# A change to a kernel

A Trainium2 kernel in raw Bass. Each change is traced through the code before it is run; then its result is given, and at the end why.

## The inputs

From the reference program:

~~~python
D_MODEL = 1024
BATCH = 1
SEQ = 256
DEPTH = 2
DEC_BATCH = 8
DEC_SEQ = 1
PAST_LEN = 1024
PAGE_SIZE = 128
BRANCH_W = D_MODEL // 2
HEAD_DIM = 64
ROPE_THETA = 500000.0
EPS = 1e-6
NEG = -1e30
FORCE = 1e9
Q_BLOCK = 128
HG_HEADS = 4
HG_K = BRANCH_W // HG_HEADS
HG_V = BRANCH_W // HG_HEADS
HG_CHUNK = 64
DSA_HEADS = BRANCH_W // HEAD_DIM
DSA_KV_HEADS = 2
IDX_HEADS = 8
IDX_DIM = 64
DSA_TOPK = 256
NSA_HEADS = BRANCH_W // HEAD_DIM
NSA_KV_HEADS = 2
CMP_BLOCK = 32
CMP_STRIDE = 16
CMP_HIDDEN = HEAD_DIM
SEL_BLOCK = 64
SEL_TOPN = 16
WINDOW = 512
DSA_KV_W = DSA_KV_HEADS * HEAD_DIM
NSA_KV_W = NSA_KV_HEADS * HEAD_DIM
IN_SPLITS = (
    HG_HEADS * HG_K, HG_HEADS * HG_K, HG_HEADS * HG_V, BRANCH_W,
    DSA_HEADS * HEAD_DIM, DSA_KV_W, DSA_KV_W, IDX_HEADS * IDX_DIM, IDX_DIM, IDX_HEADS, BRANCH_W,
    NSA_HEADS * HEAD_DIM, NSA_KV_W, NSA_KV_W, NSA_KV_W, NSA_KV_W, NSA_KV_W, NSA_KV_W, NSA_HEADS * 3, BRANCH_W,
    D_MODEL, D_MODEL, D_MODEL,
)
def setup_inputs(seed: int = 0) -> dict:
    key = jax.random.key(seed)
    ks = jax.random.split(key, 20)
    nrm = lambda k, shape, scale: scale * jax.random.normal(k, shape, jnp.float32)
    n_pages = PAST_LEN // PAGE_SIZE
    n_used = DEC_BATCH * n_pages
    n_phys = n_used + (n_used + 3) // 4
    page_table = jax.random.permutation(ks[2], n_phys)[:n_used].reshape(DEC_BATCH, n_pages).astype(jnp.int32)
    wc = min(WINDOW, PAST_LEN)
    return {
        'x_prompt': nrm(ks[0], (BATCH, SEQ, D_MODEL), 1.0),
        'x_sample': nrm(ks[1], (DEC_BATCH, DEC_SEQ, D_MODEL), 1.0),
        'cache_kv': nrm(ks[3], (DEPTH, n_phys, PAGE_SIZE, CACHE_W), 1.0),
        'page_table': page_table,
        'state_win': nrm(ks[4], (DEPTH, DEC_BATCH, wc, WIN_W), 1.0),
        'state_hgrn': nrm(ks[5], (DEPTH, DEC_BATCH, HG_HEADS, HG_K, HG_V), 0.3),
        'norm_g': 1.0 + nrm(ks[6], (DEPTH, D_MODEL), 0.02),
        'w_in': nrm(ks[7], (DEPTH, D_MODEL, IN_COLS), D_MODEL ** -0.5),
        'hgrn_lb_logits': nrm(ks[8], (DEPTH, HG_HEADS * HG_K), 0.5),
        'hgrn_onorm_g': 1.0 + nrm(ks[9], (DEPTH, HG_HEADS * HG_V), 0.02),
        'dsa_qk_norm_g': 1.0 + nrm(ks[10], (DEPTH, 2, HEAD_DIM), 0.02),
        'dsa_idx_k_norm_g': 1.0 + nrm(ks[11], (DEPTH, IDX_DIM), 0.02),
        'nsa_qk_norm_g': 1.0 + nrm(ks[12], (DEPTH, 4, HEAD_DIM), 0.02),
        'nsa_cmp_pe': nrm(ks[13], (DEPTH, 2, CMP_BLOCK, HEAD_DIM), 0.1),
        'nsa_cmp_w1': nrm(ks[14], (DEPTH, 2, CMP_BLOCK * HEAD_DIM, CMP_HIDDEN), (CMP_BLOCK * HEAD_DIM) ** -0.5),
        'nsa_cmp_b1': nrm(ks[15], (DEPTH, 2, CMP_HIDDEN), 0.01),
        'nsa_cmp_w2': nrm(ks[16], (DEPTH, 2, CMP_HIDDEN, HEAD_DIM), CMP_HIDDEN ** -0.5),
        'w_branch': nrm(ks[17], (DEPTH, 3, BRANCH_W, D_MODEL), BRANCH_W ** -0.5),
        'w_out': nrm(ks[18], (DEPTH, D_MODEL, D_MODEL), D_MODEL ** -0.5),
    }
def setup_inputs(seed=0):
    import zlib
    import numpy as np
    out = dict(_drawn_inputs(seed))
    spreads = {}
    factors = {'hgrn_onorm_g': 5.776,
     'dsa_qk_norm_g': 7.088,
     'dsa_idx_k_norm_g': 6.094,
     'nsa_qk_norm_g': 4.405,
     'nsa_cmp_pe': 5.228,
     'nsa_cmp_b1': 43.758}
    for name, (base, spread) in spreads.items():
        noise = np.random.default_rng([zlib.crc32(name.encode()), seed]).standard_normal(out[name].shape)
        drawn = base * np.exp(spread * noise) if base else spread * noise
        out[name] = jnp.asarray(drawn.astype(out[name].dtype))
    for name, factor in factors.items():
        out[name] = (out[name] * factor).astype(out[name].dtype)
    return out
~~~

## The kernel

This version passes the check below. Parts that the changes do not touch are left out, as marked.

~~~python
import numpy as np
import concourse.bass as bass
from concourse import mybir
from contextlib import ExitStack
F32 = mybir.dt.float32
I32 = mybir.dt.int32
ALU = mybir.AluOpType
ACT = mybir.ActivationFunctionType
AXX = mybir.AxisListType.X
D = 1024
LP = 256
NS = 8
LT = LP + NS
DEPTH = 2
# ... lines 15 to 18 left out
HD = 64
NH = 8
KD = D // 128
TOPK_P, TOPK_S = 64, 256
CB, CS = 32, 16
# ... lines 24 to 28 left out
CW = 832
# ... lines 30 to 34 left out
ST = CS // 2
# ... lines 36 to 39 left out
C_NQ, C_NCK, C_NSK, C_NWK, C_NBG, C_NG, C_MA = 3912, 4424, 4680, 4936, 5192, 5216, 5728
# ... lines 41 to 43 left out
def _pair(name, col, z, g, kind="T"):
# ... lines 45 to 66 left out
PAIRS = ("iq", "dq", "nq", "g1", "g2")
GROUPS = {"iq": (Z_IQ, 4, False, None), "k": (Z_IK, 5, True, [2, 1, 4, 5, 6]),
          "dq": (Z_DQ, 4, True, [0] * 4), "nq": (Z_NQ, 4, True, [3] * 4)}
FRONT = ["iq0", "iq1", "ikw", "dkv", "n1", "n2", "n3", "dq0", "ss k", "dq1", "nq0", "ss dq", "nq1"]
BEFORE = {"k": "iq", "dq": "k", "nq": "dq"}
SQUARES = {GROUPS[n][0] + i: (b, i, n) for n, b in (("k", 0), ("dq", 1), ("nq", 0)) for i in range(GROUPS[n][1])}
BACK = ["hf0", "hf1", "hq0", "hq1", "hi0", "hi1"]
GATES = ["g00", "g01", "g10", "g11", "g20", "g21"]
GATE_JOBS = [(n, j) for n in GATES for j in range(2)]
GATE_SLABS = [(f"m{_a}{i}", "mix", _a, i) for _a in range(3) for i in range(4)]
GATE_SLABS += [(f"b{_a}{i}", "branch", _a, i) for _a in range(3) for i in range(2)]
NMIX = 3 * KD
OUT_SLABS = [(f"o{i}", "out", 0, i) for i in range(4)]
SLAB_OF = {s[0]: s for s in SLABS}
STREAM = ([n for n in FRONT + BACK + GATES if n in SLAB_OF] + [s[0] for s in GATE_SLABS] + [s[0] for s in OUT_SLABS])
STREAM.insert(STREAM.index("m21"), "qr")
PADS = ("pad0", "pad1")
# ... lines 84 to 96 stand in the diff
    _s = _i % NSLOT
    SLOT_USES[_s] += 1
    SLOT_DMAS[_s] += slab_dmas(_n)
    SLOT_AT[_n] = (_s, SLOT_USES[_s], SLOT_DMAS[_s])
JOB_AT, LAST_JOB, NJOB = {}, {}, 0
for _n in FRONT + BACK + GATES:
    if _n in SLAB_OF:
# ... lines 104 to 109 left out
for _n, _kind, _a, _i in GATE_SLABS + OUT_SLABS:
# ... lines 111 to 114 left out
_off = 0
for _name, _w in (("ident", 128), ("head_ones", 128), ("ones", 128), ("cos", LT), ("sin", LT),
                  ("levels", 8 * 128), ("causal", 384), ("cmp_add", 2 * NCP), ("cmp_mul", 2 * NCP),
                  ("chunk_reset", LP), ("seq_rows", ROWS), ("own_s", NS), ("own_32", NS),
                  ("cover", NSEL), ("group_sum", ROWS), ("not_forced", NSEL), ("forced", NSEL), ("order", NSEL)):
    CONST[_name] = (_off, _w)
    _off += _w
NCONST = _off
NFIRST = 3 * 128
HALF = HD // 8
ROTATED = [*range(HALF, 2 * HALF), *range(HALF), *range(2 * HALF, 32)]
def constants():
# ... lines 127 to 161 left out
    c["group_sum"][:] = p[:, None] % ROWS // 4 == np.arange(ROWS)[None, :] // 4
    forced = np.isin(np.arange(NSEL), (0, NSEL - 2, NSEL - 1))
    c["not_forced"][:] = ~forced
# ... lines 165 to 180 stand in the diff
            return ctx.enter_context(nc.sbuf_tensor(name, shape, dt))
        def sem(name):
            return ctx.enter_context(nc.semaphore(name))
        ctx.enter_context(nc.allow_non_contiguous_dma(reason="gains and biases of a few hundred elements"))
        cst = sb("cst", [128, NCONST])
        xT = sb("xT", [128, KD, LT])
# ... lines 187 to 193 stand in the diff
        iwB = sb("iwB", [128, 64])
        tk = sb("tk", [128, 1032])
# ... lines 196 to 200 left out
        top8 = sb("top8", [128, 8])
# ... lines 202 to 215 stand in the diff
        lb1 = sb("lb1", [128, 4])
        pt = sb("pt", [1, NS * NPG], I32)
        st = sb("st", [128, 64])
# ... lines 219 to 223 left out
        def at(off, *shape, rows=128):
            n = int(np.prod(shape))
            assert off + n <= ARENA, (off, shape)
            v = arena[0:rows, off:off + n]
            if len(shape) == 2:
                v = v.rearrange("p (a b) -> p a b", a=shape[0])
            if len(shape) == 3:
                v = v.rearrange("p (a b c) -> p a b c", a=shape[0], b=shape[1])
            if len(shape) == 4:
                v = v.rearrange("p (a b c d) -> p a b c d", a=shape[0], b=shape[1], c=shape[2])
            return v
# ... lines 235 to 241 left out
        HV = at(10656, 3, BW)
# ... lines 243 to 256 left out
        S = at(14112, NS, 4, 128)
# ... lines 258 to 276 left out
        gsel = at(16896, 12, 128)
# ... lines 278 to 294 left out
        w1_flat = w1[:, :, :, :].rearrange("p a t c -> p (a t c)")
# ... lines 296 to 306 left out
        mT = at(6336, KD, LT)
# ... lines 308 to 315 stand in the diff
        def K(name, rows=128):
            o, w = CONST[name]
            return cst[0:rows, o:o + w]
        ident, head_ones, ones = K("ident"), K("head_ones"), K("ones")
        lvl = K("levels").rearrange("p (l t) -> p l t", l=8).bitcast(I32)
        causal = K("causal")
        ps = ctx.enter_context(nc.psum_tensor("ps", [128, 8, 512], F32))
        all_steps = []
        class Steps:
            def __init__(self, name, steps, lead=0):
                self.sem, self.steps, self.done, self.lead = sem(name), list(steps), 0, lead
                self.n = len(self.steps)
                all_steps.append(self)
            def __call__(self, r, step):
                return r * self.n + (self.steps.index(step) + 1 + self.lead * self.n)
            def before(self, r, step):
                assert self.lead
                return r * self.n + (self.steps.index(step) + 1)
            def mark(self, step):
# ... lines 335 to 341 stand in the diff
        ik_in = [[sem(f"ik_in{u}{i}") for i in range(2)] for u in range(2)]
        page_in = [[sem(f"page_in{i}{e}") for e in range(2)] for i in range(4)]
        win_in, rows_out, hg_out, hs_out, y_out, win_out = ([sem(f"win_in{i}") for i in range(2)], sem("rows_out"), sem("hg_out"), sem("hs_out"), sem("y_out"),
# ... lines 345 to 355 stand in the diff
        norm_a = Steps("norm_a", [f"sq {k}" for k in range(KD)] + ["rstd"])
# ... lines 357 to 366 stand in the diff
        rows_p = Steps("rows_p", ["rows"])
# ... lines 368 to 412 left out
        halves = (slice(0, HD), slice(HD, 128))
# ... lines 414 to 417 left out
        seq_cols = slice(LP, LT)
        attn = [(0, Z_DQ, Z_DK), (1, Z_NQ, Z_NSK), (2, Z_NQ, Z_NWK)]
# ... lines 420 to 457 stand in the diff
            return QR[quarter[r], c, a, o:o + 32]
# ... lines 459 to 466 left out
        def page_numbers(engine, odd, seqs=range(NS)):
# ... lines 468 to 492 left out
        def first_keys(engine, l, odd, pages):
            engine.wait_ge(at_p.sem, at_p(l, "o 21"))
            load_keys(engine, l, 0, odd, pages)
            load_values(engine, l, 0, odd, pages)
        def window_keys(engine, l, s):
            sw = state_win[bass.ds(l, 1), bass.ds(s, 1), :, :].rearrange("a b (t p) c -> p (a b t) c", t=4)
            engine.dma_start(kws[s % 2], sw[:, :, 0:128]).then_inc(win_in[s % 2], 16)
        def window_values(engine, l, s):
# ... lines 501 to 522 stand in the diff
                    slot = SLOT_AT[name][0]
                    at_ = STREAM.index(name)
                    if l and at_ < NSLOT:
                        sp.wait_ge(ga_p.sem, ga_p(l - 1, LAST_USE[LAST_IN_SLOT[slot]]))
                    if at_ >= NSLOT:
# ... lines 528 to 534 left out
                        elif old[0] == "m":
# ... lines 536 to 550 stand in the diff
                        if name == "dkv":
                            sp.wait_ge(pages_in, 16)
# ... lines 553 to 565 left out
                for h in range(4):
# ... lines 567 to 576 stand in the diff
                sp.wait_ge(hs_out, l * 16 + 16)
# ... lines 578 to 585 stand in the diff
# ... lines 586 to 611 left out
                if l + 1 < DEPTH:
# ... lines 613 to 631 stand in the diff
            pool.wait_ge(pages_in, 16)
            pages = page_numbers(pool, 1)
            for l in range(DEPTH):
                l1 = bass.ds(l, 1)
# ... lines 636 to 642 left out
                for t in range(2):
                    pool.dma_start(one(p_rows[l1, 0, t * 128:t * 128 + 128, :]), row[:, t, :]).then_inc(rows_out, 16)
                    pool.dma_start(one(p_win[l1, 0, t * 128:t * 128 + 128, :]), wrow[:, t, :]).then_inc(rows_out, 16)
                pool.dma_start(one(s_rows[l1, :, 0, :]), row[0:NS, 2, :]).then_inc(rows_out, 16)
                pool.dma_start(one(s_win[l1, :, WIN - 1, :]), wrow[0:NS, 2, :]).then_inc(rows_out, 16)
                pool.dma_start(s_win[l1, :, 0:WIN - 1, :].rearrange("a s w c -> (a s) w c"),
                               state_win[l1, :, 1:WIN, :].rearrange("a s w c -> (a s) w c")).then_inc(win_out, 16)
                pool.wait_ge(hg_a.sem, hg_a(l, "sfin"))
# ... lines 651 to 656 stand in the diff
                            nc.gpsimd.tensor_copy(XP[h2, kv, :, g * NPB:(g + 1) * NPB],
                                                  Z[h, z, 0:LP].rearrange("p (n t u) -> p t n u", t=ST, u=2)[:, :, :, u])
# ... lines 659 to 701 left out
        def _(pe):
            mm = nc.tensor.matmul
            def keep_busy(bank, n):
# ... lines 705 to 750 stand in the diff
# ... lines 751 to 764 left out
                        else:
                            o, width = job[2], job[3]
# ... lines 767 to 986 left out
                for a in range(3):
# ... lines 988 to 1009 left out
                    if a < 2:
                        pe.wait_ge(at_v.sem, at_v(l, f"ev {a}0"))
                        mix(6)
# ... lines 1013 to 1019 stand in the diff
                    last.then_inc(cp_p.sem, cp_p.mark(f"h {kv}"))
# ... lines 1021 to 1027 stand in the diff
                pe.wait_ge(cp_a.sem, cp_a(l, "hid 1"))
# ... lines 1029 to 1058 left out
                def page_transposes(u):
# ... lines 1060 to 1064 left out
                    for a, c in enumerate((128, 256)):
                        for i in range(2):
# ... lines 1067 to 1073 stand in the diff
                        pe.wait_ge(cp_v.sem, cp_v(l, f"gb {c - 1}"))
# ... lines 1075 to 1195 left out
                for a in range(3):
                    if a == 1:
                        pe.wait_ge(dc_v.sem, dc_v(l, "ev"))
                    for i in range(2):
                        v = arrived(f"b{a}{i}")
                        for dd in range(4):
# ... lines 1202 to 1206 left out
                            for j in range(4):
# ... lines 1208 to 1220 stand in the diff
                        pe.wait_ge(nx_v.sem, nx_v(l, f"x {d - 4}"))
# ... lines 1222 to 1237 stand in the diff
        @block.scalar
        def _(act):
            A = nc.scalar.activation
            def copy(out, in_, scale=1.0):
                return A(out, in_, ACT.Copy, scale=scale)
# ... lines 1243 to 1246 left out
            act.wait_ge(init_done, 2)
# ... lines 1248 to 1260 stand in the diff
                A(rstd, ps[:, 7, 0:LT], ACT.Ln, scale=1.0 / D, bias=epsb[:, :])
# ... lines 1262 to 1264 left out
                if l == 0:
                    act.wait_ge(lb_v, 1)
                    A(lbl[:, 0:DEPTH, :], lbl[:, 0:DEPTH, :], ACT.Exp).then_inc(lb_a, 1)
                def evacuate(name, only=None):
                    for j, job in enumerate(SLAB_OF[name][2]):
# ... lines 1270 to 1273 left out
                        src = ps[0:min(job[3], 128), n % 2, 0:LT]
# ... lines 1275 to 1283 left out
                        if name == "ikw":
                            b, i, _ = SQUARES[Z_IK]
# ... lines 1286 to 1543 left out
                for a in range(3):
# ... lines 1545 to 1548 left out
# ... lines 1549 to 1557 stand in the diff
            RED = nc.vector.tensor_reduce
# ... lines 1559 to 1568 left out
# ... lines 1569 to 1582 stand in the diff
                ve.wait_ge(norm_a.sem, norm_a(l, f"sq {k}"))
                last = TT(SQX[:, 0, :], SQX[:, 0, :], SQX[:, k, :], ALU.add)
                if k == KD - 1:
                    last.then_inc(norm_v.sem, norm_v.mark("sum"))
# ... lines 1587 to 1597 stand in the diff
                nc.vector.reciprocal(st[:, 4:8], st[:, 0:4])
# ... lines 1599 to 1607 stand in the diff
            for l in range(DEPTH):
                def scaled(n):
                    name, j = ("iq0", "iq1")[n // 2], n % 2
                    ve.wait_ge(proj_ready, l * NJOB + (n + 1))
                    TT(Z[:, SLAB_OF[name][2][j][1], :], ps[:, n, 0:LT], rstd, ALU.mult).then_inc(iq_v.sem, iq_v.mark(f"q {n}"))
# ... lines 1613 to 1622 left out
                for name in ("iq", "k", "dq", "nq"):
                    z, n, normed, cols = GROUPS[name]
# ... lines 1625 to 1873 left out
                def normalised(a):
                    for t, g in GH:
# ... lines 1876 to 1880 left out
                        TT(x, x, st[:, 16 + c:20 + c].unsqueeze(2).to_broadcast([128, 4, n]), ALU.mult)
# ... lines 1882 to 1888 stand in the diff
# ... lines 1889 to 2097 left out
                for d in range(KD):
                    ve.wait_ge(ga_p.sem, ga_p(l, f"o {d}"))
# ... lines 2100 to 2128 stand in the diff
    import concourse.bacc as _bacc
# ... lines 2130 to 2144 stand in the diff
~~~

## The check

Each version is built for the chip and then run in the instruction-level simulator with its race detector on. The run must end, and the outputs must be finite and agree with the reference within bounds. A version can fail by a data race, a semaphore race, a deadlock, NaN or inf, wrong values, a read of memory that it has not written, or a refusal by the build. The simulator fills memory that was never written with NaN and refuses most reads of bytes that still belong to an earlier tile. The race detector takes semaphore waits and drains, with what follows from them, as order. Queue order serves between TensorE's matmuls and transposes, except in the row-tile case below; on another engine it does not order a compute instruction's write after an earlier compute instruction's read, whatever the distance. It also counts as data races, when nothing orders them, two engines on one PSUM bank and 32-partition quadrant, reads included; two matmuls from different row tiles of one tiling mode into one bank and quadrant; and two Pool instructions in which different Q7 cores both read or both write the same 16 partitions, the cores being counted from each operand's start partition. A wait on an engine's compute instruction covers its earlier compute instructions. Most reads of SBUF or PSUM bytes last written under another tensor's name are refused, padding included.

## Change 1, to the kernel above

~~~diff
--- before.py
+++ after.py
@@ -84,13 +84,16 @@
 for _n, _next in zip(PADS, ("m03", "m12")):
     STREAM.insert(STREAM.index(_next), _n)
 NSLOT = 3
+HALVED = ("iq0", "m21")
+LOADED = [n for n in STREAM if n != "qr" and n not in PADS]
+SLAB_COLS = {n: KD * sum(w for _, w in SLAB_OF[n][1]) if n in SLAB_OF else 2048 for n in LOADED}
+SLAB_FROM, NSLAB = {}, 0
+for _n in LOADED:
+    SLAB_FROM[_n] = NSLAB
+    NSLAB += 128 * SLAB_COLS[_n]
 def slab_dmas(name):
     if name == "qr" or name in PADS:
         return 0
-    if name in SLAB_OF:
-        return len(SLAB_OF[name][1]) * (2 if name[:2] in PAIRS else 1)
-    if name[0] == "b":
-        return 1 if name[1] == "0" else 2
     return 2 if name == "m21" else 1
 SLOT_AT, SLOT_USES, SLOT_DMAS = {}, [0] * NSLOT, [0] * NSLOT
 for _i, _n in enumerate(STREAM):
@@ -165,16 +168,70 @@
     c["forced"][:] = forced * FORCE
     c["order"][:] = np.arange(NSEL) + 1
     return np.concatenate([c[n] for n in CONST], axis=1)
+def slab_layout(name, w_in, w_branch, w_out):
+    if name in SLAB_OF:
+        cols = []
+        for g, (col, width) in enumerate(SLAB_OF[name][1]):
+            cols.append(np.arange(col, col + width))
+        if name[:2] in PAIRS:
+            cols = [cols[g][64 * j:64 * j + 64] for j in range(2) for g in range(2)]
+        w = w_in[:, np.concatenate(cols)].reshape(KD, 128, -1).transpose(1, 0, 2)
+        if name in HALVED:
+            w = w.reshape(128, KD, 2, 128).transpose(0, 2, 1, 3)
+        return w
+    a, i = int(name[1]) if name[0] != "o" else 0, int(name[-1])
+    if name[0] == "m":
+        c = C_MA + D * a + 256 * i
+        return w_in[:, c:c + 256].reshape(KD, 128, 256).transpose(1, 0, 2)
+    if name[0] == "b":
+        w = w_branch[a, :, 512 * i:512 * i + 512]
+        if a == 0:
+            return w.reshape(4, 128, 512).transpose(1, 0, 2)
+        return w.reshape(2, 4, HD, 512).transpose(0, 2, 1, 3)
+    return w_out[:, 256 * i:256 * i + 256].reshape(KD, 128, 256).transpose(1, 0, 2)
+def weight_stream(w_in, w_branch, w_out):
+    return np.stack([np.concatenate([slab_layout(n, w_in[l], w_branch[l], w_out[l]).reshape(-1) for n in LOADED])
+                     for l in range(DEPTH)])
+SMALL = {}
+_off = 0
+for _name, _w in (("gx", KD), ("gains", 7), ("lbl", DEPTH * 4), ("gho", 4), ("b1", 2), ("peT", 2 * CB), ("w2", 3 * 128)):
+    SMALL[_name] = (_off, _w)
+    _off += _w
+NSMALL = _off
+NEARLY = SMALL["gho"][0]
+def small_weights(norm_g, hgrn_lb_logits, hgrn_onorm_g, dsa_qk_norm_g, dsa_idx_k_norm_g, nsa_qk_norm_g, nsa_cmp_pe,
+                  nsa_cmp_b1, nsa_cmp_w2):
+    m = np.zeros((DEPTH, 128, NSMALL), np.float32)
+    for l in range(DEPTH):
+        c = {n: m[l, :, o:o + w] for n, (o, w) in SMALL.items()}
+        c["gx"][:] = norm_g[l].reshape(KD, 128).T
+        gains = np.concatenate([dsa_qk_norm_g[l], dsa_idx_k_norm_g[l][None], nsa_qk_norm_g[l]]).T
+        pe = nsa_cmp_pe[l].transpose(2, 0, 1).reshape(HD, 2 * CB)
+        for g in (0, HD):
+            c["gains"][g:g + HD] = gains
+            c["peT"][g:g + HD] = pe
+        c["gho"][:] = hgrn_onorm_g[l].reshape(4, 128).T
+        c["b1"][:HD] = nsa_cmp_b1[l].T
+        w2 = np.zeros((128, 3, 128), np.float32)
+        for i, (kv, o) in enumerate(((0, 0), (0, HD), (1, 0))):
+            w2[:HD, i, o:o + HD] = nsa_cmp_w2[l, kv]
+        c["w2"][:] = w2.reshape(128, -1)
+        c["lbl"][:] = hgrn_lb_logits.reshape(DEPTH, 4, 128).transpose(2, 0, 1).reshape(128, DEPTH * 4)
+    return m
+def first_weights(nsa_cmp_w1):
+    w = nsa_cmp_w1.reshape(DEPTH, 2, 2, ST, 128, HD)
+    return w.transpose(0, 4, 1, 3, 2, 5)
+def tokens_last(x_prompt, x_sample):
+    x = np.concatenate([x_prompt[0], x_sample[:, 0]], axis=0)
+    return x.reshape(LT, KD, 128).transpose(2, 1, 0)
 def branch_gate_rows():
-    m = np.zeros((24, 3, 4, 128), np.float32)
+    m = np.zeros((4, 32, 3, 4, 128), np.float32)
     for h in range(NH):
         for c in range(3):
-            m[h * 3 + c, c, h % 4, (h // 4) * HD:(h // 4 + 1) * HD] = 1
-    return m.reshape(24, 12 * 128)
-def hybrid_step(nc, x_prompt, x_sample, cache_kv, page_table, state_win, state_hgrn, norm_g, w_in,
-                hgrn_lb_logits, hgrn_onorm_g, dsa_qk_norm_g, dsa_idx_k_norm_g, nsa_qk_norm_g, nsa_cmp_pe,
-                nsa_cmp_w1, nsa_cmp_b1, nsa_cmp_w2, w_branch, w_out, const, gate_rows,
-                y_prompt, y_sample, p_rows, p_win, p_hgrn, s_rows, s_win, s_hgrn):
+            m[:, h * 3 + c, c, h % 4, (h // 4) * HD:(h // 4 + 1) * HD] = 1
+    return m.reshape(128, 12, 128)
+def hybrid_step(nc, x_cols, cache_kv, page_table, state_win, state_hgrn, weights, small_w, cmp_w1, const, gate_rows,
+                y_cols, p_rows, p_win, p_hgrn, s_rows, s_win, s_hgrn):
     ctx = ExitStack()
     with ctx:
         def sb(name, shape, dt=F32):
@@ -187,7 +244,6 @@
         hT = sb("hT", [128, KD, LT])
         slab = sb("slab", [128, NSLOT, 2048])
         w1 = sb("w1", [128, 2, ST, 128])
-        w2 = sb("w2", [HD, 3, 128])
         Y = sb("Y", [128, 3, 4, LT])
         QF = sb("QF", [128, 3, 64])
         QC = sb("QC", [128, 2, NS * (ROWS + NH)])
@@ -202,14 +258,10 @@
         kn = sb("kn", [128, 3, NS])
         vn = sb("vn", [NS, 3, 128])
         gbs = sb("gbs", [128, 12, NS])
-        gx = sb("gx", [128, KD])
-        gains = sb("gains", [128, 7])
-        small_row = sb("small_row", [128, 128])
-        gains_row, norm_row = small_row[64:71, 0:HD], small_row[32:32 + KD, :]
-        pe_row = small_row[0:CB, :].rearrange("p (a d) -> p a d", a=2)
-        gho = sb("gho", [128, 4])
-        peT = sb("peT", [128, 2, CB])
-        b1 = sb("b1", [128, 2])
+        small = sb("small", [128, NSMALL])
+        gx, gains, lbl_in, gho, b1 = (small[:, SMALL[n][0]:sum(SMALL[n])] for n in ("gx", "gains", "lbl", "gho", "b1"))
+        peT = small[:, SMALL["peT"][0]:sum(SMALL["peT"])].rearrange("p (a t) -> p a t", a=2)
+        w2 = small[0:HD, SMALL["w2"][0]:sum(SMALL["w2"])].rearrange("p (i c) -> p i c", i=3)
         hbias = sb("hbias", [128, 2])
         lbl = sb("lbl", [128, DEPTH + 1, 4])
         lb = sb("lb", [128, 4])
@@ -308,8 +360,6 @@
         mtmp = at(8448, 2, LT)
         spill = nc.dram_tensor("spill", [128, KD * LT], F32, kind="Internal").ap()
         idle = at(30400, LT)
-        xr = at(24000, 2, D)
-        xsr = at(26048, D)[0:NS]
         SQX = at(18208, KD, LT)
         XG = at(10656, KD, LT)
         rstd = at(23500, LT)
@@ -335,7 +385,8 @@
                 assert self.steps[self.done % len(self.steps)] == step, (step, self.steps, self.done)
                 self.done += 1
                 return 1
-        consts_in, x_in, pages_in, small_in = sem("consts_in"), sem("x_in"), sem("pages_in"), sem("small_in")
+        consts_in, pages_in, small_in = sem("consts_in"), sem("pages_in"), sem("small_in")
+        x_in, iq_in = [sem(f"x_in{i}") for i in range(4)], sem("iq_in")
         w1_in, rest_in = sem("w1_in"), sem("rest_in")
         S_in, gsel_in, v_in = sem("S_in"), sem("gsel_in"), [sem(f"v_in{i}") for i in range(2)]
         slab_in = [sem(f"slab_in{i}") for i in range(NSLOT)]
@@ -345,11 +396,8 @@
                                                     sem("win_out"))
         init_done, windows = sem("init_done"), sem("windows")
         x_ready = sem("x_ready")
-        first_in, lb_in = sem("first_in"), sem("lb_in")
+        first_in = sem("first_in")
         idle_set = sem("idle_set")
-        nx_p = Steps("nx_p", [f"xT {k}" for k in range(KD)])
-        small_v = Steps("small_v", ["small"])
-        x0_a = Steps("x0_a", [f"x {k}" for k in range(KD)])
         nx_v = Steps("nx_v", [f"x {k}" for k in range(KD)])
         lb_v, lb_a = sem("lb_v"), sem("lb_a")
         proj_ready, proj_free = sem("proj_ready"), sem("proj_free")
@@ -357,10 +405,7 @@
         norm_v = Steps("norm_v", ["sum"] + [f"hT {k}" for k in range(KD)])
         xg_v = Steps("xg_v", [f"g {k}" for k in range(KD)])
         iq_v = Steps("iq_v", [f"q {n}" for n in range(4)])
-        norm_p = Steps("norm_p", ["small", "sum"])
-        y_p = Steps("y_p", [f"y {k}" for k in range(KD)] + ["ys"])
-        y_a = Steps("y_a", ["y 0", "y 1"])
-        y_v = Steps("y_v", ["y 0", "y 1", "ys"])
+        norm_p = Steps("norm_p", ["sum"])
         grp_a = Steps("grp_a", ["sq k", "rs k", "sq dq", "rs dq", "sq nq", "rs nq"])
         grp_p = Steps("grp_p", ["ss k", "ss dq", "ss nq"])
         grp_v = Steps("grp_v", ["zr iq", "zr k", "zr dq", "zr nq"])
@@ -420,38 +465,19 @@
         def values(a, t):
             return (row[:, t, 128:256], row[:, t, 704:832], wrow[:, t, 128:256])[a]
         def slab_view(name):
-            slot = SLOT_AT[name][0]
-            k = 4 if name[0] == "b" else KD
-            return slab[:, slot, :].rearrange("p (k c) -> p k c", k=k)
+            v = slab[:, SLOT_AT[name][0], 0:SLAB_COLS[name]]
+            return v.rearrange("p (k c) -> p k c", k=4 if name[0] == "b" else KD)
+        def stationary(name, job, k):
+            if name == "iq0":
+                return slab[:, SLOT_AT[name][0], (job[2] // 128 * KD + k) * 128:(job[2] // 128 * KD + k + 1) * 128]
+            return slab_view(name)[:, k, job[2]:job[2] + job[3]]
         def slab_sources(name, l):
-            v = slab_view(name)
-            wl = w_in[bass.ds(l, 1), :, :].rearrange("a (k p) c -> p (a k) c", k=KD)
-            if name in SLAB_OF:
-                out, o = [], 0
-                for g, (col, width) in enumerate(SLAB_OF[name][1]):
-                    src = wl[:, :, col:col + width]
-                    if name[:2] in PAIRS:
-                        for j in range(2):
-                            c = 128 * j + 64 * g
-                            out.append((v[:, :, c:c + 64], src[:, :, 64 * j:64 * j + 64]))
-                    else:
-                        out.append((v[:, :, o:o + width], src))
-                    o += width
-                return out
-            a, i = int(name[1]) if name[0] != "o" else 0, int(name[-1])
-            if name[0] == "m":
-                c = C_MA + D * a + 256 * i
-                if name == "m21":
-                    return [(v[:, k:k + 4, :], wl[:, k:k + 4, c:c + 256]) for k in (0, 4)]
-                return [(v[:, :, :], wl[:, :, c:c + 256])]
-            if name[0] == "b":
-                wb = w_branch[bass.ds(l, 1), a, :, 512 * i:512 * i + 512]
-                if a == 0:
-                    return [(v[:, :, :], wb.rearrange("a (j p) d -> p (a j) d", j=4))]
-                w = wb.rearrange("a (g j p) d -> g p (a j) d", g=2, j=4)
-                return [(v[h, :, :], w[g]) for g, h in enumerate(halves)]
-            wo = w_out[bass.ds(l, 1), :, 256 * i:256 * i + 256]
-            return [(v[:, :, :], wo.rearrange("a (k p) c -> p (a k) c", k=KD))]
+            n = SLAB_COLS[name]
+            src = weights[l, SLAB_FROM[name]:SLAB_FROM[name] + 128 * n].rearrange("(p c) -> p c", p=128)
+            dst = slab[:, SLOT_AT[name][0], 0:n]
+            if name not in HALVED:
+                return [(dst, src)]
+            return [(dst[:, c:c + n // 2], src[:, c:c + n // 2]) for c in (0, n // 2)]
         QR = slab[:, SLOT_AT["qr"][0], :].rearrange("p (c a x) -> p c a x", c=4, a=2)
         def queries_of(r, c, a, s):
             o = s * 32 - s % 4 * NH
@@ -501,22 +527,14 @@
             sw = state_win[l, s].rearrange("(t p) c -> p t c", t=4)
             engine.dma_start(Vw[:, s, :, :], sw[:, :, 128:256]).then_inc(v_in[1], 16)
         def small_loads(engine, l):
-            l1 = bass.ds(l, 1)
-            engine.dma_start(norm_row, norm_g[l1, :].rearrange("a (k p) -> (a k) p", k=KD)).then_inc(small_in, 16)
-            engine.dma_start(gains_row[0:2, :], dsa_qk_norm_g[l1].rearrange("a g d -> (a g) d")).then_inc(small_in, 16)
-            engine.dma_start(gains_row[2:3, :], dsa_idx_k_norm_g[l1]).then_inc(small_in, 16)
-            engine.dma_start(gains_row[3:7, :], nsa_qk_norm_g[l1].rearrange("a g d -> (a g) d")).then_inc(small_in, 16)
-            engine.dma_start(pe_row, nsa_cmp_pe[l1].rearrange("a k s d -> s (a k) d")).then_inc(small_in, 16)
-            engine.dma_start(gho[:, :], hgrn_onorm_g[l1, :].rearrange("a (h v) -> v (a h)", h=4)).then_inc(rest_in, 16)
-            engine.dma_start(b1[0:HD, :], nsa_cmp_b1[l1].rearrange("a k d -> d (a k)")).then_inc(rest_in, 16)
-            for i, (kv, c) in enumerate(((0, 0), (0, HD), (1, 0))):
-                engine.dma_start(w2[:, i, c:c + HD], nsa_cmp_w2[l, kv]).then_inc(rest_in, 16)
+            engine.dma_start(small[:, 0:NEARLY], small_w[l, :, 0:NEARLY]).then_inc(small_in, 16)
+            engine.dma_start(small[:, NEARLY:], small_w[l, :, NEARLY:]).then_inc(rest_in, 16)
         @block.sync
         def _(sp):
-            sp.dma_start(cst[:, 0:NFIRST], const[:, 0:NFIRST]).then_inc(first_in, 16)
-            for t in range(2):
-                sp.dma_start(xr[:, t, :], x_prompt[0, t * 128:t * 128 + 128]).then_inc(x_in, 16)
-            sp.dma_start(xsr, x_sample.rearrange("s o d -> s (o d)")).then_inc(x_in, 16)
+            def x_columns(i):
+                sp.dma_start(xT[:, 2 * i:2 * i + 2, :], x_cols[:, 2 * i:2 * i + 2, :]).then_inc(x_in[i], 16)
+            x_columns(0)
+            x_columns(1)
             for l in range(DEPTH):
                 l1 = bass.ds(l, 1)
                 def send(name, parts=slice(None)):
@@ -536,15 +554,21 @@
                             sp.wait_ge(mx_p.sem, mx_p(l, LAST_USE[old]))
                         else:
                             sp.wait_ge(ga_p.sem, ga_p(l, LAST_USE[old]))
-                    for dst, src in slab_sources(name, l)[parts]:
-                        sp.dma_start(dst, src).then_inc(slab_in[slot], 16)
+                    for i, (dst, src) in enumerate(slab_sources(name, l)[parts]):
+                        if name == "iq0" and i == 0:
+                            sp.dma_start(dst, src).then_inc(iq_in, 16)
+                            if l == 0:
+                                x_columns(2)
+                                x_columns(3)
+                        else:
+                            sp.dma_start(dst, src).then_inc(slab_in[slot], 16)
                 for name in FRONT:
                     if name in SLAB_OF:
                         send(name)
                     if l == 0 and name == "iq0":
+                        sp.dma_start(cst[:, 0:NFIRST], const[:, 0:NFIRST]).then_inc(first_in, 16)
+                    if l == 0 and name == "iq1":
                         sp.dma_start(cst[:, NFIRST:], const[:, NFIRST:]).then_inc(consts_in, 16)
-                        for i in range(DEPTH):
-                            sp.dma_start(lbl[:, i, :], hgrn_lb_logits[i].rearrange("(h k) -> k h", h=4)).then_inc(lb_in, 16)
                         sp.dma_start(pt[:, :], page_table.rearrange("(o a) b -> o (a b)", o=1)).then_inc(pages_in, 16)
                         pages = {}
                     if l == 0 and name in ("dkv", "n1", "n2", "n3"):
@@ -567,10 +591,7 @@
                     sp.dma_start(S[:, :, h, :], state_hgrn[l1, :, h].rearrange("a s k v -> k (a s) v")).then_inc(S_in, 16)
                 for name in GATES[3:] + STREAM[len(SLABS):len(SLABS) + 3]:
                     send(name)
-                for kv in range(2):
-                    for k in range(2):
-                        sp.dma_start(w1[:, kv, :, k * HD:k * HD + HD],
-                                     nsa_cmp_w1[l, kv].rearrange("(k t q) c -> k q t c", k=2, t=ST)[k]).then_inc(w1_in, 16)
+                sp.dma_start(w1_flat, cmp_w1[l]).then_inc(w1_in, 16)
                 for name in ("m03", "m10"):
                     send(name)
                 sp.wait_ge(hg_out, l * 16 + 16)
@@ -578,8 +599,7 @@
                 for name in ("m11", "m12"):
                     send(name)
                 sp.wait_ge(at_p.sem, at_p(l, "o 21"))
-                for q in range(4):
-                    sp.dma_start(gsel[32 * q:32 * q + 24], gate_rows.rearrange("r (n c) -> r n c", n=12)).then_inc(gsel_in, 16)
+                sp.dma_start(gsel, gate_rows).then_inc(gsel_in, 16)
                 first_keys(sp, l, 0, pages)
                 window_keys(sp, l, 0)
                 for name in ("m13", "m20"):
@@ -613,19 +633,13 @@
                     small_loads(sp, l + 1)
                 for name in STREAM[STREAM.index("b10"):]:
                     send(name)
-            for t in range(2):
-                sp.wait_ge(y_a.sem, y_a(0, f"y {t}"))
-                sp.wait_ge(y_v.sem, y_v(0, f"y {t}"))
-                for i in range(2):
-                    sp.dma_start(y_prompt[0, i * 128:i * 128 + 128, t * 512:t * 512 + 512], xr[:, i, t * 512:t * 512 + 512]).then_inc(y_out, 16)
-            sp.wait_ge(y_v.sem, y_v(0, "ys"))
-            sp.dma_start(y_sample.rearrange("s o d -> s (o d)"), xsr).then_inc(y_out, 16)
-            sp.wait_ge(y_out, 80)
+            for i in range(KD):
+                sp.wait_ge(nx_v.sem, nx_v(DEPTH - 1, f"x {i}"))
+                sp.dma_start(y_cols[:, i, :], xT[:, i, :]).then_inc(y_out, 16)
+            sp.wait_ge(y_out, KD * 16)
         @block.gpsimd
         def _(pool):
-            nc.gpsimd.memset(w2[:, :, :], 0.0)
             nc.gpsimd.memset(QF[:, :, :], 0.0)
-            nc.gpsimd.memset(small_row[:, :], 0.0)
             nc.gpsimd.memset(QC[:, :, :], 0.0)
             nc.gpsimd.memset(HVs, 0.0)
             pool.drain().then_inc(init_done, 1)
@@ -651,6 +665,7 @@
                 pool.dma_start(p_hgrn[l1, 0].rearrange("a h k v -> k (a h) v"), cb[:, :, 0:128]).then_inc(hg_out, 16)
                 pool.wait_ge(hg_v.sem, hg_v(l, "sn 1"))
                 pool.dma_start(s_hgrn[l1].rearrange("a s h k v -> k (a s) h v"), S[:, :, :, :]).then_inc(hs_out, 16)
+                pool.wait_ge(rest_in, l * 16 + 16)
                 for u, h2 in enumerate(halves):
                     for kv, z in enumerate((Z_NCK, Z_NCV)):
                         for g, h in enumerate(halves):
@@ -705,46 +720,37 @@
                 for _ in range(n):
                     mm(ps[:, bank, 0:LT], idle[:, 0:128], idle, start=True, stop=True)
             pe.wait_ge(idle_set, 1)
-            keep_busy(5, 9)
-            pe.wait_ge(first_in, 16)
+            keep_busy(5, 5)
             pe.wait_ge(init_done, 2)
-            def small_transposes(l):
-                pe.wait_ge(small_in, l * 80 + 80)
-                nc.tensor.transpose(ps[:, 7, 384:455], small_row[0:71, :], ident[0:71, 0:71]).then_inc(norm_p.sem, norm_p.mark("small"))
             def sum_squares(l):
                 pe.wait_ge(norm_v.sem, norm_v(l, "sum"))
+                pe.wait_ge(first_in, 16)
                 mm(ps[:, 7, 0:LT], ones, SQX[:, 0, :], start=True, stop=True).then_inc(norm_p.sem, norm_p.mark("sum"))
-            small_transposes(0)
-            pe.wait_ge(x_in, 48)
-            for k in range(KD):
-                c = slice(k * 128, k * 128 + 128)
-                if k == KD - 1:
-                    pe.wait_ge(small_v.sem, small_v(0, "small"))
-                for t in range(2):
-                    nc.tensor.transpose(ps[:, k, t * 128:t * 128 + 128], xr[:, t, c], ident)
-                nc.tensor.transpose(ps[:, k, LP:LT], xsr[:, c], ident[0:NS, 0:NS]).then_inc(nx_p.sem, nx_p.mark(f"xT {k}"))
             pe.sem_inc(skey_p.sem, skey_p.n)
             for l in range(DEPTH):
                 def project(name, only=None):
                     slot, use, dmas = SLOT_AT[name]
                     v = slab_view(name)
-                    pe.wait_ge(slab_in[slot], (l * SLOT_DMAS[slot] + dmas) * 16)
+                    if name != "iq0":
+                        pe.wait_ge(slab_in[slot], (l * SLOT_DMAS[slot] + dmas) * 16)
                     jobs = SLAB_OF[name][2]
                     for j, job in enumerate(jobs):
                         if only not in (None, j):
                             continue
                         n = JOB_AT[name, j]
+                        if n == 0:
+                            pe.wait_ge(iq_in, l * 16 + 16)
+                        if n == 1:
+                            pe.wait_ge(slab_in[slot], (l * SLOT_DMAS[slot] + dmas) * 16)
                         if n < 4:
-                            if l == 0:
-                                pe.wait_ge(x0_a.sem, x0_a(0, f"x {n}"))
-                            else:
+                            if l:
                                 pe.wait_ge(nx_v.sem, nx_v(l - 1, f"x {4 + n}"))
                             for k in range(KD):
                                 if n == 0:
                                     pe.wait_ge(xg_v.sem, xg_v(l, f"g {k}"))
                                 if n == 1 and k == 3:
                                     sum_squares(l)
-                                last = mm(ps[:, n, 0:LT], v[:, k, job[2]:job[2] + 128], XG[:, k, :], start=(k == 0), stop=(k == KD - 1))
+                                last = mm(ps[:, n, 0:LT], stationary(name, job, k), XG[:, k, :], start=(k == 0), stop=(k == KD - 1))
                             last.then_inc(proj_ready, 1)
                             continue
                         if n in (4, 5):
@@ -1013,7 +1019,7 @@
                         pe.wait_ge(at_v.sem, at_v(l, f"s {a + 1}01"))
                         mix(0)
                 pe.wait_ge(windows, l + 1)
-                pe.wait_ge(w1_in, l * 64 + 64)
+                pe.wait_ge(w1_in, l * 16 + 16)
                 for kv in range(2):
                     for t in range(ST):
                         last = mm(ps[:, kv, 0:2 * NPB + 2], w1[:, kv, t, :], XP[:, kv, t, :], start=(t == 0), stop=(t == ST - 1))
@@ -1021,7 +1027,7 @@
                 mix(2)
                 pe.wait_ge(at_v.sem, at_v(l, "ev 21"))
                 pe.wait_ge(cp_a.sem, cp_a(l, "hid 0"))
-                pe.wait_ge(rest_in, l * 80 + 80)
+                pe.wait_ge(rest_in, l * 16 + 16)
                 for g in range(2):
                     last = mm(ps[:, 4, 0:NCP], w2[:, g, :], hidP[:, 0, g * NPB:g * NPB + NCP], start=(g == 0), stop=(g == 1))
                 last.then_inc(cp_p.sem, cp_p.mark("out 0"))
@@ -1067,7 +1073,7 @@
                             o = a * 256 + i * 128
                             last = nc.tensor.transpose(ps[:, 4 + u % 2, o:o + 128], kst[:, j, i, c:c + 128], ident)
                     last.then_inc(pg_p.sem, pg_p.mark(f"T {u}"))
-                pe.wait_ge(gsel_in, l * 64 + 64)
+                pe.wait_ge(gsel_in, l * 16 + 16)
                 pe.wait_ge(cp_v.sem, cp_v(l, "nb"))
                 for c in range(3):
                     if c:
@@ -1208,13 +1214,6 @@
                                 last = mm(ps[:, d % 4, 0:LT], v[:, j, dd * 128:dd * 128 + 128], Y[:, a, j, :], start=(j == 0), stop=(j == 3))
                             last.then_inc(ga_p.sem, ga_p.mark(f"b {a} {d}"))
                 pe.wait_ge(ga_v.sem, ga_v(l, "b 2 7"))
-                ends = l == DEPTH - 1
-                def rows_again(k):
-                    pe.wait_ge(nx_v.sem, nx_v(l, f"x {k}"))
-                    c = slice((k % 4) * 128, (k % 4) * 128 + 128)
-                    for t in range(2):
-                        last = nc.tensor.transpose(ps[:, 4 + 2 * t + k // 4, c], xT[:, k, t * 128:t * 128 + 128], ident)
-                    last.then_inc(y_p.sem, y_p.mark(f"y {k}"))
                 for d in range(KD):
                     v = arrived(f"o{d // 2}")
                     if d >= 4:
@@ -1222,16 +1221,6 @@
                     for k in range(KD):
                         last = mm(ps[:, d % 4, 0:LT], v[:, k, (d % 2) * 128:(d % 2) * 128 + 128], mT[:, k, :], start=(k == 0), stop=(k == KD - 1))
                     last.then_inc(ga_p.sem, ga_p.mark(f"o {d}"))
-                    if ends and d >= 2:
-                        rows_again(d - 2)
-                    if not ends and d == 1:
-                        small_transposes(l + 1)
-                if ends:
-                    rows_again(KD - 2)
-                    rows_again(KD - 1)
-            for k in range(KD):
-                last = nc.tensor.transpose(ps[0:NS, k // 4, (k % 4) * 128:(k % 4) * 128 + 128], xT[:, k, seq_cols], ident)
-            last.then_inc(y_p.sem, y_p.mark("ys"))
         LARGEST = float(np.finfo(np.float32).max)
         IW_SCALE = NH ** -0.5 * HD ** -0.5
         taken = float(np.float32(TAKEN))
@@ -1248,13 +1237,10 @@
             small_loads(nc.scalar, 0)
             for l in range(DEPTH):
                 A(spare[:, :], epsb[:, :], ACT.Ln)
-                if l == 0:
-                    for k in range(KD):
-                        act.wait_ge(nx_p.sem, nx_p(0, f"xT {k}"))
-                        copy(xT[:, k, :], ps[:, k, 0:LT]).then_inc(x0_a.sem, x0_a.mark(f"x {k}"))
-                    act.drain()
                 for k in range(KD):
-                    if l:
+                    if l == 0:
+                        act.wait_ge(x_in[k // 2], 16)
+                    else:
                         act.wait_ge(nx_v.sem, nx_v(l - 1, f"x {k}"))
                     A(SQX[:, k, :], xT[:, k, :], ACT.Square).then_inc(norm_a.sem, norm_a.mark(f"sq {k}"))
                 act.wait_ge(norm_p.sem, norm_p(l, "sum"))
@@ -1549,9 +1535,6 @@
                     last.then_inc(ga_a.sem, ga_a.mark(f"sg {a}"))
                 take(3, ACT.Sigmoid)
                 take(5, ACT.Sigmoid)
-            for t in range(2):
-                act.wait_ge(y_p.sem, y_p(0, f"y {4 * t + 3}"))
-                copy(xr[:, 0, t * 512:t * 512 + 512], ps[:, 4 + t, :]).then_inc(y_a.sem, y_a.mark(f"y {t}"))
         @block.vector
         def _(ve):
             TT, TS, STT, TC = nc.vector.tensor_tensor, nc.vector.tensor_scalar, nc.vector.scalar_tensor_tensor, nc.vector.tensor_copy
@@ -1569,14 +1552,6 @@
             for q, h in enumerate(quarter):
                 ve.memset(sgn[h, :], -1.0 if q in (1, 2) else 1.0)
             ve.drain().then_inc(init_done, 1)
-            def small(l):
-                ve.wait_ge(norm_p.sem, norm_p(l, "small"))
-                TC(gx[:, :], ps[:, 7, 416:416 + KD])
-                for h in halves:
-                    TC(gains[h, :], ps[0:HD, 7, 448:455])
-                    for a, r in enumerate(halves):
-                        TC(peT[h, a, :], ps[r, 7, 384:384 + CB])
-                ve.drain().then_inc(small_v.sem, small_v.mark("small"))
             def weighted(l, k):
                 TS(XG[:, k, :], xT[:, k, :], gx[:, k:k + 1], None, ALU.mult).then_inc(xg_v.sem, xg_v.mark(f"g {k}"))
             def square_added(l, k):
@@ -1587,11 +1562,11 @@
                 else:
                     ve.drain()
             def lower_bounds():
-                ve.wait_ge(lb_in, 32)
                 ve.wait_ge(consts_in, 16)
-                RED(st[:, 0:4], lbl[:, 0:DEPTH, :].rearrange("p l h -> p h l"), AXX, ALU.max)
-                ve.drain()
-                TT(lbl[:, 0:DEPTH, :], lbl[:, 0:DEPTH, :], st[:, 0:4].unsqueeze(1).to_broadcast([128, DEPTH, 4]), ALU.subtract).then_inc(lb_v, 1)
+                logits = lbl_in.rearrange("p (l h) -> p l h", l=DEPTH)
+                RED(st[:, 0:4], logits.rearrange("p l h -> p h l"), AXX, ALU.max)
+                ve.drain()
+                TT(lbl[:, 0:DEPTH, :], logits, st[:, 0:4].unsqueeze(1).to_broadcast([128, DEPTH, 4]), ALU.subtract).then_inc(lb_v, 1)
                 ve.wait_ge(lb_a, 1)
                 RED(st[:, 0:4], lbl[:, 0:DEPTH, :].rearrange("p l h -> p h l"), AXX, ALU.add)
                 ve.drain()
@@ -1599,9 +1574,9 @@
                 ve.drain()
                 TT(lbl[:, 0:DEPTH, :], lbl[:, 0:DEPTH, :], st[:, 4:8].unsqueeze(1).to_broadcast([128, DEPTH, 4]), ALU.mult)
                 ve.drain().then_inc(x_ready, 1)
-            small(0)
+            ve.wait_ge(small_in, 16)
             for k in range(KD):
-                ve.wait_ge(x0_a.sem, x0_a(0, f"x {k}"))
+                ve.wait_ge(x_in[k // 2], 16)
                 weighted(0, k)
             for k in range(1, KD):
                 square_added(0, k)
@@ -1882,7 +1857,7 @@
                         ve.drain().then_inc(at_v.sem, at_v.mark(f"n {a}{t}{g}"))
                 masked(0, 0)
                 ve.wait_ge(hg_a.sem, hg_a(l, "rs"))
-                ve.wait_ge(rest_in, l * 80 + 80)
+                ve.wait_ge(rest_in, l * 16 + 16)
                 rs = HSQ.rearrange("p (h t) -> p h t", h=4)
                 for h in range(4):
                     STT(HO[:, h, :], HO[:, h, :], gho[:, h:h + 1], rs[:, h, :], ALU.mult, ALU.mult)
@@ -2100,29 +2075,20 @@
                     TT(xT[:, d, :], xT[:, d, :], ps[:, d % 4, 0:LT], ALU.add).then_inc(nx_v.sem, nx_v.mark(f"x {d}"))
                     if l + 1 < DEPTH and d >= 2:
                         if d == 2:
-                            small(l + 1)
+                            ve.wait_ge(small_in, (l + 2) * 16)
                         ve.drain()
                         for k in range(3) if d == 2 else [d]:
                             weighted(l + 1, k)
                         square_added(l + 1, d - 1)
                 if l + 1 < DEPTH:
                     square_added(l + 1, KD - 1)
-                if l == DEPTH - 1:
-                    for t in range(2):
-                        ve.wait_ge(y_p.sem, y_p(0, f"y {4 * t + 3}"))
-                        TC(xr[:, 1, t * 512:t * 512 + 512], ps[:, 6 + t, :]).then_inc(y_v.sem, y_v.mark(f"y {t}"))
-                    ve.wait_ge(y_p.sem, y_p(0, "ys"))
-                    TC(xsr.rearrange("p (b c) -> p b c", b=2), ps[0:NS, 0:2, :]).then_inc(y_v.sem, y_v.mark("ys"))
                 TT(lb[:, :], lb[:, :], lbl[:, bass.ds(l + 1, 1), :].rearrange("p a h -> p (a h)"), ALU.add)
                 ve.drain()
                 TS(lb1[:, :], lb[:, :], -1.0, 1.0, ALU.mult, ALU.add)
                 ve.drain().then_inc(x_ready, 1)
         for steps in all_steps:
             assert steps.done and steps.done % steps.n == 0, (steps.steps[0], steps.done, steps.n)
-_INS = ['x_prompt', 'x_sample', 'cache_kv', 'page_table', 'state_win', 'state_hgrn', 'norm_g', 'w_in',
-        'hgrn_lb_logits', 'hgrn_onorm_g', 'dsa_qk_norm_g', 'dsa_idx_k_norm_g', 'nsa_qk_norm_g', 'nsa_cmp_pe',
-        'nsa_cmp_w1', 'nsa_cmp_b1', 'nsa_cmp_w2', 'w_branch', 'w_out']
-_OUTS = [(1, LP, D), (NS, 1, D), (DEPTH, 1, LP, CW), (DEPTH, 1, LP, 256), (DEPTH, 1, 4, 128, 128),
+_OUTS = [(128, KD, LT), (DEPTH, 1, LP, CW), (DEPTH, 1, LP, 256), (DEPTH, 1, 4, 128, 128),
          (DEPTH, NS, 1, CW), (DEPTH, NS, WIN, 256), (DEPTH, NS, 4, 128, 128)]
 def kernel(**inputs):
     import numpy as _np
@@ -2130,15 +2096,25 @@
     from concourse import mybir as _mybir
     from concourse.bass_utils import run_bass_kernel_spmd as _run
     nc = _bacc.Bacc("TRN2", target_bir_lowering=False, num_devices=1)
-    given = {name: _np.ascontiguousarray(inputs[name]) for name in _INS}
+    a = {name: _np.asarray(value) for name, value in inputs.items()}
+    given = {"x_cols": tokens_last(a["x_prompt"], a["x_sample"])}
+    for name in ("cache_kv", "page_table", "state_win", "state_hgrn"):
+        given[name] = a[name]
+    given["weights"] = weight_stream(a["w_in"], a["w_branch"], a["w_out"])
+    given["small_w"] = small_weights(a["norm_g"], a["hgrn_lb_logits"], a["hgrn_onorm_g"], a["dsa_qk_norm_g"], a["dsa_idx_k_norm_g"],
+                                     a["nsa_qk_norm_g"], a["nsa_cmp_pe"], a["nsa_cmp_b1"], a["nsa_cmp_w2"])
+    given["cmp_w1"] = first_weights(a["nsa_cmp_w1"]).reshape(DEPTH, 128, 2 * ST * 128)
     given["const"] = constants()
     given["gate_rows"] = branch_gate_rows()
     arrays, args = {}, []
-    for name, a in given.items():
-        arrays[f"in_{name}_dram"] = a
-        args.append(nc.dram_tensor(f"in_{name}_dram", a.shape, _mybir.dt.from_np(a.dtype), kind="ExternalInput").ap())
+    for name, x in given.items():
+        x = _np.ascontiguousarray(x)
+        arrays[f"in_{name}_dram"] = x
+        args.append(nc.dram_tensor(f"in_{name}_dram", x.shape, _mybir.dt.from_np(x.dtype), kind="ExternalInput").ap())
     for i, shape in enumerate(_OUTS):
         args.append(nc.dram_tensor(f"out_{i}_dram", shape, _mybir.dt.float32, kind="ExternalOutput").ap())
     hybrid_step(nc, *args)
     r = _run(nc, [arrays], core_ids=[0])
-    return tuple(r.results[0][f"out_{i}_dram"] for i in range(len(_OUTS)))
+    out = [r.results[0][f"out_{i}_dram"] for i in range(len(_OUTS))]
+    y = out[0].transpose(2, 1, 0).reshape(LT, D)
+    return (y[:LP].reshape(1, LP, D), y[LP:].reshape(NS, 1, D), *out[1:])
~~~

### Trace

1. Hunks, in order.
 - Slab tables: `HALVED`, `LOADED`, `SLAB_COLS`, `SLAB_FROM`. `slab_dmas` is 0, 1, or 2 for m21.
 - Host packers: `slab_layout`, `weight_stream`, `small_weights`, `first_weights`, `tokens_last`. `branch_gate_rows` becomes [128,12,128].
 - SBUF: w2, gx, gains, small_row, gho, peT and b1 give way to `small` [128, NSMALL]. xr and xsr go.
 - Semaphores: `x_in` is four, `iq_in` is new. lb_in, nx_p, small_v, x0_a, y_p, y_a and y_v go. norm_p keeps "sum".
 - `slab_view` is narrowed. `stationary` is new. Slab sources are flat.
 - SP: x columns, the order of the constants, w1 in one DMA, gsel in one, y straight from xT.
 - Pool: two memsets go, a `rest_in` wait comes.
 - PE: input, small and output transposes go. Waits change on first_in, iq_in, w1_in, rest_in, gsel_in.
 - ACT and Vector: layer 0 waits on x_in. `small(l)` becomes small_in waits. `lower_bounds` reads lbl_in. Output copies go.

2. Slab counts. iq0 issues two DMAs: i=0 does `.then_inc(iq_in, 16)`, i=1 increments slab_in[0]. `slab_dmas("iq0")` is 1, which agrees. PE for n=0 waits iq_in at l*16+16 (16, then 32), and for n=1 waits slab_in at its count. m21 issues two on slab_in and counts 2; every other loaded slab issues one and counts 1. Can a later DMA of slot 0 fill the count while iq0's second half is in flight? The next slab in that slot is sent only after the old one's last use, and that use follows PE's n=1 wait. In layer 1, iq0 waits on ga_p of the slot's last user. No shared count.

3. Does `stationary` address what was packed? For iq0, w is (128, 8, 256), reshaped (128,8,2,128) and transposed to (128,2,8,128). Job 0, k=0 is flat 0:128; job 1 (job[2]=128), k=7 is (8+7)*128=1920:2048. The first DMA half is columns 0:1024, exactly job 0's eight blocks. iq1 is unhalved and is read through `slab_view`, width 256, as packed.

4. Pair order: the old code placed group g, half j at 128j+64g. The new list runs j outer, g inner, giving the same offsets. Narrower slabs use c equal to the sum of widths, so job offsets stay inside a k row. m21's halves are columns 0:1024 and 1024:2048, k 0-3 and 4-7, as before. Branch a=0 gives (128,4,512). For a>0, reshape(2,4,64,512).transpose(0,2,1,3) puts partition at g*64+p, matching the old `(g j p)`. Source spans are 128*n elements at SLAB_FROM, and concatenation uses the same LOADED order.

5. w1: the old form put `(k t q) c` at w1[q,kv,t,k*64+c]. first_weights gives (l,q,kv,t,k,c). Equal, and 2*8*128 columns match w1_flat. One DMA, wait l*16+16: agrees.

6. gate_rows: row 32q+h*3+c, column block c*4+h%4, half h//4. Old content on rows 0-23 of each quadrant, zeros on 24-31. Could the eight extra rows overwrite something live in the arena at 16896? Any full-height view there already overlapped the old 24-row write, and this DMA stands behind the same `at_p(l, "o 21")`. A view confined to rows 24-31 is not printed. gsel_in 16 agrees.

7. `small` offsets: gx 0, gains 8, lbl 15, gho 23, b1 27, peT 29, w2 93, total 477, NEARLY 23. Both DMAs cover all 128 rows, with host zeros in the pads, so the removed memsets of w2 and small_row leave no NaN. w2 rows 0:64, blocks (0,0), (0,64), (1,0) match the old destinations. gains and peT are duplicated at partitions 0 and 64. The removed tensors took 2388 bytes per partition and the new one takes 1908, so space shrinks.

8. Who orders the first reads? gx: Vector waits `small_in` 16 before weighted(0,0). lbl_in is read on Vector after that wait. gho: Vector waits rest_in l*16+16. w2: PE waits rest_in. peT used to be ready through small_v; its pool-side readers now stand after the added `pool.wait_ge(rest_in, l * 16 + 16)`. gains readers on ACT, if any, follow proj_ready, which follows xg_v, which follows small_in.

9. Layer 1 reload: `small_loads(sp, l + 1)` now overwrites gx, gains and peT directly, whereas the old code reached them later through PE and Vector. Can layer 0 still be reading them? gx is read by weighted(0,k), at the start. peT feeds the matmuls behind `windows`, before w2's use, and w2 was already overwritten at this spot. The gains reads are the sharpest question. The reload stands just ahead of b10, so m23 has been sent. Stream positions from qr are qr, m21, m22, m23, so m23 takes qr's slot and waits for the last use of the decode queries. Key normalisation precedes scoring, so those reads are over. The body of the wait for qr is left out, and so are the gains reads. Vector's wait is (l+2)*16=32 at d=2, which agrees with two DMAs in all.

10. Inputs. x_in[i] loads k=2i, 2i+1; ACT and Vector each wait `x_in[k // 2]` at 16. SP issues all four without a wait before them. k=0 uses x_in[0], k=3 x_in[1], k=7 x_in[3]. tokens_last yields (128,8,264), matching xT. With x0_a gone, PE in layer 0 writes banks 0-3 with no wait; the only earlier PE output is bank 5 from keep_busy, and no reader of banks 0-3 exists yet. Bank 7 gets its first write in sum_squares, behind norm_v "sum" and first_in 16, so `ones` has landed.

11. Can the start deadlock? PE at n=1, k=3 waits for norm_v "sum"; Vector needs small_in, x_in and norm_a; ACT needs x_in and init_done 2, from the Pool and Vector drains. None waits on proj_ready. SP sends iq0, first constants, iq1, the rest, then pt ahead of dkv's pages_in wait. No cycle.

12. lower_bounds: RED over logits writes st, drain, TT writes lbl[:,0:2]. ACT's Exp waits lb_v, Vector waits lb_a. The host layout (p, l*4+h) matches the `(l h)` view. The reload of lbl_in comes a layer later.

13. Output: for each i SP waits nx_v(1, f"x {i}") = 9+i, then sends xT[:, i]. Vector writes that slice once in layer 1 and PE no longer reads xT. The final wait is 8*16=128. The host transpose (2,1,0) restores token rows, and the other outputs keep their order in _OUTS and arguments. All removed Steps have lost their marks and waits together, and norm_p marks one "sum" per layer, so the closing assertion holds.

14. Arena 24000-26048 was once filled by xr. A padding read that leaned on it would now meet never-written bytes; no printed line reads it so.

15. Weighing: no fault in the printed lines. The riskiest new accesses are the DMAs over gains and peT for layer 1, closed by their place after the m23 send, with Vector's small_in wait at 32 for gains and Pool's `rest_in` wait for peT. Residual risk lies in left-out readers. The forecast is a pass.

Verdict before the run: it passes the check (chance of passing: 85 in 100).

### Result

The version passed the check.

## Why change 1 passed

A near version failed with a data race:

~~~text
RaceCondition: Single-core race (core 0)
READ(small) without proper synchronization with prior op WRITE(small) that updates rest_in to 16, but this READ only waited on rest_in >= 0. The prior op is SDMA packets on HWDGE queue of Activation (qActDynamicHW) engines 0,1,2,3,4,5,6,7,8,9,10,11,12,13,14,15 (#1 on engine 0).
Prior Instruction I-8773 : ACT DMACopy out=[dt.float32@small_set+23:[[477, 128], [1, 454]]] in=[dt.float32@in_small_w_dram_set+23:[[477, 128], [1, 454]]] queue=qActDynamicHW mode=Copy oob_is_err=True cce_op=AluOpType.bypass single_packet=False ant_dge_precooked=True  update:S[rest_in]+=16
[cut]
~~~

From that version to this one:

~~~diff
--- before.py
+++ after.py
@@ -666,4 +666,5 @@
                 pool.wait_ge(hg_v.sem, hg_v(l, "sn 1"))
                 pool.dma_start(s_hgrn[l1].rearrange("a s h k v -> k (a s) h v"), S[:, :, :, :]).then_inc(hs_out, 16)
+                pool.wait_ge(rest_in, l * 16 + 16)
                 for u, h2 in enumerate(halves):
                     for kv, z in enumerate((Z_NCK, Z_NCV)):
~~~

The change most easily breaks at peT. Before it, Vector copied peT out of PSUM in `small(l)` and signalled `small_v`. Now peT is columns 29 to 92 of `small`, inside the second DMA, `small[:, NEARLY:]` with `NEARLY` 23, which raises `rest_in`. It therefore no longer arrives with `small_in` or through a Vector copy. Pool's line `pool.wait_ge(rest_in, l * 16 + 16)` stands before the XP block and orders what Pool reads of `small` there.

The near version lacks only that line. Its message names the writer: the ACT-queue DMA at `small_set+23`, 454 columns (477 - 23), which updates `rest_in` to 16. The READ had waited only on `rest_in >= 0`. The read's instruction is cut off and Pool's use of peT is left out, so a Pool read of peT is likely, not named. That the one added wait cures the race supports this.

The deciding rule is in the message and the check: a read of DMA-written bytes must be ordered after the DMA, here by a wait that covers it. The DMA skill page agrees: only the full 16 means that all data landed. PE and Vector keep their own waits at `l * 16 + 16` for w2 and gho. The simulator's pass settles nothing about a chip.

The trace in hindsight. The forecast was right. Step 8 decided it, naming the added `rest_in` wait for peT; step 15 ranked the layer 1 reload as riskier. Step 10's "with no wait" is false: for n = 0 PE waits on `iq_in` at 16 and on `xg_v` for each k; only a bank wait is absent. Step 12's "comes a layer later" is false: `small_loads(sp, l + 1)` is issued at l = 0, ahead of b10. Step 8 never closed b1, which shares the second DMA. Its peT and gains readers, and the end of the layer 0 reads in step 9, rest on left-out lines. The pass settles those, the gsel rows of step 6 and the arena padding of step 14, for this simulator run.

To carry over. When a tensor once filled by an engine's copy becomes a slice of a DMA-loaded buffer, list each engine that reads it and check that each is ordered after the semaphore of the DMA that carries those columns, at its full count.
